# RWKV token mixing with gated convolution, then a top-4-of-32 expert layer

A Trainium2 kernel in raw Bass, and a series of changes to it. Each change is traced through the code, then its result is given.

SyncE streams the projection weights into a ring of buffers, and TensorE projects the normed input block by block into PSUM banks 0 to 3, from which ScalarE and VectorE take each block under `blk_done`, `blk_scaled`, `blk_shifted` and `blk_copied`. The RWKV part then handles four chunks of 64 tokens as two pairs: within a pair, chunk p works in PSUM banks `A[p]`, `B[p]` and `X[p]`, building the triangular inverse in `mE` and turning V, AA, Kt and mE. TensorE, VectorE and ScalarE each count their steps in `pe_l[p]`, `dve_l[p]` and `act_l[p]`, and the offsets NPE, ND and NA carry those counts into the second pair. A serial loop over the four chunks then updates the state through banks 0 to 3 and normalises the output. The output projection, the router, a loop over 32 experts and the final norm follow, all ordered by explicit semaphores.

## The inputs

The reference program's inputs, by name, type and shape:

~~~text
x: float32 [1, 256, 1024]
norm_mix_g: float32 [1, 1024]
w_in: float32 [1, 1024, 8480]
conv_w: float32 [1, 3, 1024]
shift_mu: float32 [1, 3360]
decay_w0: float32 [1, 1024]
decay_w2: float32 [1, 64, 1024]
iclr_a0: float32 [1, 1024]
iclr_a2: float32 [1, 64, 1024]
gate_g2: float32 [1, 160, 1024]
k_k: float32 [1, 1024]
k_a: float32 [1, 1024]
r_k: float32 [1, 16, 64]
ln_x_g: float32 [1, 1024]
ln_x_b: float32 [1, 1024]
w_out: float32 [1, 1024, 1024]
norm_ffn_g: float32 [1, 1024]
router_w: float32 [1, 1024, 32]
router_b: float32 [1, 32]
exp_w1: float32 [1, 32, 1024, 2048]
exp_b1: float32 [1, 32, 2048]
exp_w2: float32 [1, 32, 1024, 1024]
exp_b2: float32 [1, 32, 1024]
norm_final_g: float32 [1024]
~~~

## The kernel

This version passes the check below. Parts that the changes do not touch are left out, as marked.

~~~python
from contextlib import ExitStack
import numpy as np
import concourse.bass as bass
from concourse import mybir
ALU = mybir.AluOpType
ACT = mybir.ActivationFunctionType
F32 = mybir.dt.float32
BF16 = mybir.dt.bfloat16
I32 = mybir.dt.int32
U32 = mybir.dt.uint32
AX_X = mybir.AxisListType.X
P = 128
T = 256
D = 1024
TT = T // P
KT = D // P
HEAD = 64
E = 32
TOP = 4
CAP = 64
NORM_EPS, GN_EPS = 1e-5, 64e-5
ALPHA, LIMIT = 1.702, 7.0
KAPPA = float(np.exp(-0.5))
FAR = 1.0e4
COL_GB, COL_GC, COL_XIN = 0, D, 2 * D
COL_R, COL_K, COL_V = 3 * D, 4 * D, 5 * D
COL_LORA = 6 * D
LORA = 288
COL_GATE_CONV = COL_LORA + LORA
COL_GATE_RWKV = COL_GATE_CONV + D
CHUNK = 512
NCH = T // HEAD
CONSTS = [("ident", P), ("above", P), ("head_ones", P), ("ones", P), ("slot", P), ("expert", E), ("pick", E),
# ... lines 34 to 39 left out
NCONST = _n
PARAMS = [("norm_mix_g", 8), ("mu_r", 8), ("mu_k", 8), ("mu_v", 8), ("mu_lora", 3), ("w0", 8), ("a0", 8),
# ... lines 42 to 46 left out
NPAR = _n
# ... lines 48 to 60 left out
def build(nc, x, w_in, w_out, norm_ffn_g, norm_final_g, w2, a2, g2, router_w, router_b,
          exp_w1, exp_b1, exp_w2, exp_b2, params, consts, out):
    with ExitStack() as ctx:
        def sb(name, shape, dt=F32):
            return ctx.enter_context(nc.sbuf_tensor(name, shape, dt))
        def sem(name):
            return ctx.enter_context(nc.semaphore(name))
# ... lines 68 to 74 left out
        Y = SW
# ... lines 76 to 91 left out
        C = lambda n, w=P: cst[:, C_AT[n]:C_AT[n] + w]
        pc = lambda n, m, h=P: par[0:h, P_AT[n] + m:P_AT[n] + m + 1]
        ps = [ctx.enter_context(nc.psum_tensor(f"ps{i}", [P, 512], F32)) for i in range(8)]
        UNIT = KT * HEAD
# ... lines 96 to 134 left out
        act_step = sem("act_step")
        pe_l = [sem(f"pe_l{i}") for i in range(2)]
        dve_l = [sem(f"dve_l{i}") for i in range(2)]
        act_l = [sem(f"act_l{i}") for i in range(2)]
        e1_made = [sem(f"e1_made{i}") for i in range(2)]
        z_done = sem("z_done")
# ... lines 141 to 178 left out
        round_ready = sem("round_ready")
        stream = [(w_in, COL_LORA, LORA)]
        for c0 in (COL_K, COL_R, COL_V, COL_GC, COL_XIN, COL_GB, COL_GATE_CONV, COL_GATE_RWKV):
            stream += [(w_in, c0, CHUNK), (w_in, c0 + CHUNK, CHUNK)]
        NIN = len(stream)
        stream += [(w_out, 0, CHUNK), (w_out, CHUNK, CHUNK)]
        LOADS = [n % 3 for n in range(NIN)] + [0, 1]
        def chunk(n):
            s = 2 * LOADS[n]
            return ring[:, s:s + 2, :].rearrange("p s c -> p (s c)").rearrange("p (k c) -> p k c", k=KT)
        def chunk_in(n):
            return slot_in[2 * LOADS[n]], 16 * LOADS[0:n + 1].count(LOADS[n])
        def buffer_before(n):
            return max(i for i in range(n) if LOADS[i] == LOADS[n])
        blocks = [(0, 0, P), (0, P, P), (0, 2 * P, 32)]
        for n in range(1, NIN):
            blocks += [(n, i * P, P) for i in range(CHUNK // P)]
        N_SHIFT = 27
        def blocks_until(n):
            last = max(i for i, blk in enumerate(blocks) if blk[0] == n)
            return last + 1 + (3 * KT if last >= N_SHIFT else 0)
        NPE, ND, NA = 21, 15, 13
        def flat_ring(i):
            return ring[:, i]
        def shifted(b):
            n, _, h = blocks[b]
            if b < 3:
                return CS[0:h, b, :]
            return (Kt, R, V)[(b - 3) // 8][:, (b - 3) % 8, :]
        SLOT = [8, 9, 10, 11, 4, 5, 6, 7, 0, 1, 2, 3]
        HB = flat(i_XN).rearrange("p (t d) -> p t d", t=TT)
        HN = flat(i_CS).rearrange("p (t d) -> p t d", t=TT)
        HNT = arr(flat(i_TMP))
        H3 = work[:, i_GC:i_GC + 2].rearrange("p a n -> p (a n)")[:, 0:3072].bitcast(BF16).rearrange(
            "p (t s d) -> p t s d", t=TT, s=3)
        h3tmp = (flat(i_GB)[:, 1024:2048], left1[:])
        b1f = flat(i_XI)
        b1s = flat(i_G2)[:, 0:1024].bitcast(BF16)
        b1m = flat(i_G2)[0:3 * E, 1024:2048].bitcast(BF16)
        b2f = flat(i_XI)[0:3 * E, 0:1024]
        b2s = flat(i_G2)[0:3 * E, 1024:1536].bitcast(BF16)
        b2m = flat(i_G2)[0:3 * E, 1536:2048].bitcast(BF16)
        xe, glu, sig, lin = (flat(i_XI)[:, 512 * i:512 * i + 512] for i in range(4))
# ... lines 222 to 241 left out
        def _(sp):
# ... lines 243 to 245 left out
            sp.dma_start(par[:], params).then_inc(const_in, 16)
            for n, (w, c0, width) in enumerate(stream):
                if n >= 3:
                    sp.wait_ge(blk_done, blocks_until(buffer_before(n)))
# ... lines 250 to 257 left out
            def load_expert(e, it):
                for j in range(2):
                    sp.wait_ge(w_used, it * 12 + 4 * j + 4)
                    src = exp_w1[0, bass.ds(e, 1), j * 4 * P:(j + 1) * 4 * P, :].rearrange(
                        "a (p s) n -> p (a s n)", s=4)
                    dst = ring[:, SLOT[4 * j]:SLOT[4 * j] + 4, :].rearrange("p s n -> p (s n)")
                    sp.dma_start(dst, src).then_inc(expert_in[j], 16)
                for j in range(2):
                    sp.wait_ge(w_used, it * 12 + 2 * j + 10)
                    src = exp_w2[0, bass.ds(e, 1), j * 4 * P:(j + 1) * 4 * P, :].rearrange(
                        "a (p s) n -> p (a s n)", s=4)
                    dst = ring[:, SLOT[8 + 2 * j]:SLOT[8 + 2 * j] + 2, :].rearrange("p s n -> p (s n)")
                    sp.dma_start(dst, src).then_inc(expert_in[2 + j], 16)
            with sp.Fori(0, E) as e:
                load_expert(e, e)
# ... lines 273 to 285 left out
        def _(pe):
# ... lines 287 to 297 left out
            def bank_free(b):
                if b < 4:
                    pe.wait_ge(xn_ready, KT)
                elif b - 4 < N_SHIFT:
                    pe.wait_ge(blk_shifted, b - 3)
                else:
                    pe.wait_ge(blk_copied, b - 3 - N_SHIFT)
            def project(b, n, c0, width):
                bank_free(b)
                s, v = chunk_in(n)
                pe.wait_ge(s, v)
                for k in range(KT):
                    last = mm(ps[b % 4][0:width, 0:T], chunk(n)[:, k, c0:c0 + width], XN[:, k, :],
                              start=k == 0, stop=k == KT - 1)
                last.then_inc(blk_done, 1)
            def head_sums(src, banks):
                for i, b in enumerate(banks):
                    last = mm(ps[b][:, :], C("head_ones"), src[:, 512 * i:512 * i + 512], start=True, stop=True)
                last.then_inc(pe_sum, 1)
            for b in range(N_SHIFT):
                n, c0, width = blocks[b]
                project(b, n, c0, width)
            pe.wait_ge(lora_in, 64)
            pe.wait_ge(lora_act, 3)
            b = N_SHIFT
            for kind in range(3):
                for m in range(KT):
                    bank_free(b)
                    o, cs = ps[b % 4][:, 0:T], slice(m * P, (m + 1) * P)
                    if kind == 0:
                        last = mm(o, flat(i_GB)[0:64, cs], CS[0:64, 0, :], start=True, stop=True)
# ... lines 329 to 334 left out
                    b += 1
            for i in range(N_SHIFT, len(blocks)):
                n, c0, width = blocks[i]
                project(b, n, c0, width)
                b += 1
                if i == N_SHIFT + 7:
                    pe.wait_ge(dve_step, 1)
                    head_sums(flat(i_TMP), (4, 5, 6, 7))
                if i == N_SHIFT + 23:
                    pe.wait_ge(dve_step, 4)
                    head_sums(flat(i_BON), (4, 5, 6, 7))
            rows = lambda q: slice(HEAD * q, HEAD * q + HEAD)
            cols = lambda m: slice(HEAD * m, HEAD * m + HEAD)
            toks = lambda c: slice(HEAD * c, HEAD * c + HEAD)
            def product(bank, lhs, rhs, opens=None, closes=None):
                for m in range(KT):
                    for q in range(2):
                        o, a, b_ = ps[bank][rows(q), cols(m)], lhs(q, m), rhs(q, m)
                        if opens is None:
                            last = mm(o, a, b_, start=True, stop=True)
                        else:
                            last = mm(o, a, b_, start=opens and m == 0, stop=closes, skip_group_check=True)
                return last
            def turn(bank, src):
                for m in range(KT):
                    for q in range(2):
                        last = mm(ps[bank][rows(q), cols(m)], src(q, m), C("ident64", 64)[rows(q)], start=True, stop=True)
                return last
            def turn_apart(banks, src):
                for m in range(KT):
                    for q in range(2):
                        last = nc.tensor.transpose(ps[banks[q]][0:HEAD, cols(m)], src(q, m), C("ident64", 64)[rows(q)])
                return last
            heads = lambda t, c: (lambda q, m: t[rows(q), m, toks(c)])
            mat = lambda t: (lambda q, m: t[rows(q), cols(m)])
            state = lambda c: (lambda q, m: st[rows(q), c % 2, m, :])
            pe.wait_ge(dve_step, 5)
            for pair in range(2):
                A, B, X = (4, 6), (5, 7), (0, 1)
                chunks = (2 * pair, 2 * pair + 1)
                n_d, n_a = pair * ND, pair * NA
                for p, c in enumerate(chunks):
                    if pair:
                        pe.wait_ge(dve_l[p], n_d)
                    product(A[p], heads(AA, c), heads(KK, c)).then_inc(pe_l[p], 1)
                    product(B[p], heads(KK, c), heads(AA, c)).then_inc(pe_l[p], 1)
                for p, c in enumerate(chunks):
                    pe.wait_ge(dve_l[p], n_d + 1)
                    product(A[p], heads(AA, c), heads(R, c)).then_inc(pe_l[p], 1)
                    pe.wait_ge(dve_l[p], n_d + 3)
                    product(B[p], heads(Kt, c), heads(KK, c)).then_inc(pe_l[p], 1)
                for p, c in enumerate(chunks):
                    pe.wait_ge(dve_l[p], n_d + 4)
                    product(A[p], mat(mAT[p]), mat(mA[p])).then_inc(pe_l[p], 1)
                    pe.wait_ge(dve_l[p], n_d + 5)
                    product(B[p], heads(Kt, c), heads(R, c)).then_inc(pe_l[p], 1)
                if pair == 0:
                    pe.wait_ge(dve_step, 6)
                for p, c in enumerate(chunks):
                    pe.wait_ge(act_l[p], n_a + 1)
                    pe.wait_ge(e1_made[p], pair + 1)
                    product(A[p], mat(mA2[p]), mat(mE1[p])).then_inc(pe_l[p], 1)
                    pe.wait_ge(dve_l[p], n_d + 6)
                    pe.wait_ge(blk_copied, len(blocks) + 24 - N_SHIFT)
                    turn_apart((B[p], X[p]), heads(V, c)).then_inc(pe_l[p], 1)
                for n, src in ((8, AA), (9, Kt)):
                    for p, c in enumerate(chunks):
                        pe.wait_ge(dve_l[p], n_d + n - 1)
                        product(A[p], mat(mA2[p]), mat(mE[c])).then_inc(pe_l[p], 1)
                        pe.wait_ge(act_l[p], n_a + 2 * n - 13)
                        turn_apart((B[p], X[p]), heads(src, c)).then_inc(pe_l[p], 1)
                for lv in range(3):
                    for p, c in enumerate(chunks):
                        pe.wait_ge(dve_l[p], n_d + 9 + 2 * lv)
                        if lv == 0:
                            pe.wait_ge(act_l[p], n_a + 7)
                        turn_apart((A[p], X[p]), mat(mE[c])).then_inc(pe_l[p], 1)
                        product(B[p], mat(mL[p]), mat(mE[c])).then_inc(pe_l[p], 1)
                    for p, c in enumerate(chunks):
                        pe.wait_ge(act_l[p], n_a + 9 + 2 * lv)
                        pe.wait_ge(dve_l[p], n_d + 10 + 2 * lv)
                        product(A[p], mat(mPT[p]), mat(mP[p])).then_inc(pe_l[p], 1)
            Z, U, S_, Y_ = 0, 1, 2, 3
            def turn_y(c):
                pe.wait_ge(y_normed, c + 1)
                if c >= 2:
                    pe.wait_ge(merged, c - 1)
                turn(6 + c % 2, mat(yt[c % 2])).then_inc(y_turned, 1)
            pe.wait_ge(blk_copied, len(blocks) + 24 - N_SHIFT)
            last = product(Z, mat(mAK[0]), heads(V, 0), True, True)
            last.then_inc(z_done, 1)
            for p in range(2):
                pe.wait_ge(dve_l[p], 2 * ND)
            for c in range(NCH):
                if c:
                    pe.wait_ge(s_taken, c)
                    product(Z, heads(KK, c), state(c), False, True).then_inc(z_done, 1)
                if c >= 2:
                    turn_y(c - 2)
                if c < NCH - 1:
                    product(S_, heads(Kt, c), heads(V, c), True, False)
                pe.wait_ge(z_taken, c + 1)
                product(U, mat(mE[c]), mat(zb)).then_inc(u_made, 1)
                if c:
                    pe.wait_ge(y_taken, c)
                product(Y_, mat(mRK[c]), heads(V, c), True, False)
                if c:
                    product(Y_, heads(R, c), state(c), False, False)
                pe.wait_ge(u_taken, c + 1)
                if c < NCH - 1:
                    product(S_, heads(AA, c), mat(ub), False, True).then_inc(s_made, 1)
                    product(Z, mat(mAK[c + 1]), heads(V, c + 1), True, False)
                product(Y_, mat(mRB[c]), mat(ub), False, True).then_inc(y_made, 1)
            pe.wait_ge(y_made, NCH)
            pe.sem_inc(w_used, 8)
            OUT = ((4, 5), (0, 1))
            def out_product(t, half, k0, n=4):
                s, v = chunk_in(NIN + half)
                pe.wait_ge(s, v)
                for k in range(k0, k0 + n):
                    last = mm(ps[OUT[t][half]][:, :], Y[:, k, t * P:(t + 1) * P], chunk(NIN + half)[:, k, :],
                              start=k == 0, stop=k == KT - 1)
                return last
            def turn_hn(t):
                pe.wait_ge(dve_h, 2 + 2 * t)
                for k in range(KT):
                    last = nc.tensor.transpose(ps[(2, 6)[t] + k // 4][:, (k % 4) * P:(k % 4) * P + P],
                                               HN[:, t, k * P:(k + 1) * P], C("ident"))
                    if k % 4 == 3:
                        last.then_inc(pe_h, 1)
            def route(t):
                pe.wait_ge(act_h, 3 + 3 * t)
                for k in range(KT):
                    last = mm(ps[4 + t][:, 0:E], HNT[:, k, t * P:(t + 1) * P], rw[:, k, :],
                              start=k == 0, stop=k == KT - 1)
                last.then_inc(pe_h, 1)
# ... lines 471 to 492 left out
            def every_fourth(k):
                return slice(4 * P * (k // 4) + k % 4, 4 * P * (k // 4 + 1), 4)
            def gather():
                for k in range(KT):
                    for t in range(TT):
                        for s in range(3):
                            last = mm(ps[6][:, k * CAP:(k + 1) * CAP], H3[:, t, s, every_fourth(k)],
                                      sel[:, t, :], start=t + s == 0, stop=t + s == 3)
                last.then_inc(gathered, 1)
            def combine(count):
                pe.wait_ge(y_ready, count)
                for t in range(TT):
                    for half in range(2):
                        last = mm(ps[2 * t + half][:, :], gts[64 * half:64 * half + 64, t * P:(t + 1) * P],
                                  yb[64 * half:64 * half + 64, :], start=False, stop=False, skip_group_check=True)
                last.then_inc(combined, 1)
# ... lines 509 to 569 left out
        def _(act):
# ... lines 571 to 578 left out
            for k in range(KT):
                act.wait_ge(xt_done, k + 1)
                af(XN[:, k, :], ps[k % 4][:, 0:T], ACT.Copy, scale=pc("norm_mix_g", k)).then_inc(xn_ready, 1)
            act.wait_ge(dve_rms, 3)
            for b in range(N_SHIFT):
                h = blocks[b][2]
                act.wait_ge(blk_done, b + 1)
                af(shifted(b), ps[b % 4][0:h, 0:T], ACT.Copy, scale=inv[0:h, b:b + 1]).then_inc(blk_scaled, 1)
                if b == 2:
                    act.wait_ge(blk_shifted, 3)
# ... lines 589 to 592 left out
            act.wait_ge(xt_done, KT)
            b = N_SHIFT
            for kind, dst in enumerate((SW, AA, G, GC, XI, GB, G1, G2)):
                for m in range(KT):
                    act.wait_ge(blk_done, b + 1)
                    o, i = dst[:, m, :], ps[b % 4][:, 0:T]
                    if kind == 0:
                        af(o, i, ACT.Sigmoid, bias=pc("w0", m)).then_inc(blk_copied, 1)
                    elif kind == 1:
                        af(o, i, ACT.Sigmoid, bias=pc("a0", m)).then_inc(blk_copied, 1)
                    elif kind < 6:
                        af(o, i, ACT.Copy).then_inc(blk_copied, 1)
                    else:
                        af(o, i, ACT.Sigmoid).then_inc(blk_copied, 1)
                    b += 1
                if kind == 3:
                    act.wait_ge(dve_step, 2)
                    af(flat(i_TMP), flat(i_TMP), ACT.Sqrt).then_inc(act_step, 1)
                if kind == 4:
                    act.wait_ge(dve_step, 3)
                    af(flat(i_SW), flat(i_SW), ACT.Exp, scale=-KAPPA).then_inc(act_step, 1)
                    af(flat(i_TMP), flat(i_CS), ACT.Exp, scale=-KAPPA).then_inc(act_step, 1)
                    act.wait_ge(act_step, 3)
                    af(flat(i_CS), flat(i_CS), ACT.Exp, scale=KAPPA).then_inc(act_step, 1)
                    af(dec[:], dec[:], ACT.Exp, scale=-KAPPA).then_inc(act_step, 1)
            act.wait_ge(act_step, 5)
            af(gn[:, 0, 0, 0:1], col[:, 31:32], ACT.Sqrt).then_inc(act_step, 1)
            act.dma_start(rw, router_w[0].rearrange("(k p) e -> p k e", p=P)).then_inc(late_in, 16)
            act.dma_start(rb, router_b[0:1, :].partition_broadcast(P)).then_inc(late_in, 16)
            rows = lambda q: slice(HEAD * q, HEAD * q + HEAD)
            toks = lambda c: slice(HEAD * c, HEAD * c + HEAD)
            by_m = lambda t: t.rearrange("p (m n) -> p m n", m=KT)
            for pair in range(2):
                A, B, X = (4, 6), (5, 7), (0, 1)
                chunks = (2 * pair, 2 * pair + 1)
                for p in range(2):
                    act.wait_ge(pe_l[p], pair * NPE + 5)
                    af(mA2[p], ps[A[p]][:, :], ACT.Copy).then_inc(act_l[p], 1)
                for k, dst in ((8, V), (10, AA), (12, Kt)):
                    for p, c in enumerate(chunks):
                        act.wait_ge(pe_l[p], pair * NPE + k)
                        for q, bank in enumerate((B[p], X[p])):
                            af(dst[rows(q), :, toks(c)], by_m(ps[bank][0:HEAD, :]), ACT.Copy).then_inc(act_l[p], 1)
                for lv in range(3):
                    for p in range(2):
                        act.wait_ge(pe_l[p], pair * NPE + 13 + 3 * lv)
                        for q, bank in enumerate((A[p], X[p])):
                            af(mPT[p][rows(q), :], ps[bank][0:HEAD, :], ACT.Copy).then_inc(act_l[p], 1)
                if pair == 0:
                    act.wait_ge(factors_ready, 5)
                    for s in range(3):
                        act.dma_start(b1f[E * s:E * s + E, :], exp_b1[0]).then_inc(b1_in, 16)
            def take_z(c):
                act.wait_ge(z_done, c + 1)
                af(zb[:], ps[0][:, :], ACT.Copy).then_inc(z_taken, 1)
            def take_u(c):
                act.wait_ge(u_made, c + 1)
                af(ub[:], ps[1][:, :], ACT.Copy).then_inc(u_taken, 1)
            def square_y(c):
                act.wait_ge(y_centred, c + 1)
                af(sq, yt[c % 2], ACT.Square).then_inc(y_squared, 1)
            def root_y(c):
                act.wait_ge(y_var, c + 1)
                af(gn[:, c % 2, 2, :], gn[:, c % 2, 1, :], ACT.Sqrt, scale=1.0 / HEAD,
                   bias=col[:, 31:32]).then_inc(y_root, 1)
            for c in range(NCH):
                take_z(c)
                if c:
                    square_y(c - 1)
# ... lines 662 to 664 left out
                if c == 1:
                    act.wait_ge(b1_split, 7)
                    for s in range(3):
                        act.dma_start(b2f[E * s:E * s + E, :], exp_b2[0]).then_inc(b2_in, 16)
                    act.wait_ge(dve_l[1], 2 * ND)
                    act.dma_start(gffn, norm_ffn_g[0:1, :].partition_broadcast(P)).then_inc(late_in, 16)
                    act.dma_start(gfin, norm_final_g.partition_broadcast(P)).then_inc(late_in, 16)
# ... lines 672 to 674 left out
            root_y(NCH - 1)
            def root_of_squares(t, src, dst, ready, n, signal):
                act.wait_ge(ready, n)
                af(HN[:, t, :], HB[:, t, :], ACT.Square, accum_out=col[:, src + t:src + t + 1]).then_inc(act_chain, 1)
                squares[0] += 1
                act.wait_ge(act_chain, squares[0])
                af(col[:, dst + t:dst + t + 1], col[:, src + t:src + t + 1], ACT.Sqrt, scale=1.0 / D,
                   bias=col[:, 30:31]).then_inc(signal, 1)
            squares = [0]
            def part(s_, t):
                if s_ == 0:
                    act.wait_ge(dve_h, 2 + 2 * t)
                else:
                    act.wait_ge(h3_left, 2 * (s_ - 1) + t + 1)
                af(H3[:, t, s_, :], HN[:, t, :] if s_ == 0 else h3tmp[t], ACT.Copy).then_inc(h3_cast, 1)
            for t in range(TT):
                root_of_squares(t, 8, 12, dve_h, 1 + 2 * t, act_h)
                for half in range(2):
                    act.wait_ge(pe_h, 3 * t + half + 1)
                    af(HNT[:, 4 * half:4 * half + 4, t * P:(t + 1) * P],
                       ps[(2, 6)[t] + half][:, :].rearrange("p (k n) -> p k n", k=4), ACT.Copy).then_inc(act_h, 1)
                part(0, t)
            for t in range(TT):
# ... lines 698 to 703 left out
            act.wait_ge(gathered, 1)
            af(xe, ps[6][:, :], ACT.Copy).then_inc(xe_ready, 1)
            act.wait_ge(rounds_in, 1)
            n_rounds = act.value_load(rounds[0:1, 0:1], min_val=1, max_val=4)
            with act.Fori(0, n_rounds) as r:
                with act.Fori(0, E) as e:
# ... lines 710 to 712 left out
                    act.wait_ge(gathered, it + 2)
                    af(xe, ps[6][:, :], ACT.Copy).then_inc(xe_ready, 1)
                    act.wait_ge(act_turned, it + 1)
                    af(actT, ps[4][:, :], ACT.Copy).then_inc(at_ready, 1)
            for t in range(TT):
                root_of_squares(t, 16, 20, dve_h, 8 + t, act_h)
        @block.gpsimd
        def _(pool):
# ... lines 721 to 723 left out
            def first_e(pair):
                for p in range(2):
                    pool.wait_ge(pe_l[p], pair * NPE + 5)
                    ptt(by_m(mE1[p]), by_m(mAT[p]), C("ident64", 64).unsqueeze(1).to_broadcast([P, KT, HEAD]),
                        ALU.add).then_inc(e1_made[p], 1)
            per_feature = lambda name: par[:, P_AT[name]:P_AT[name] + KT].unsqueeze(2).to_broadcast([P, KT, T])
            first_e(0)
            pool.wait_ge(dve_step, 6)
            pool.wait_ge(blk_copied, 8 * KT)
            ptt(G, G, G2, ALU.mult).then_inc(factors_ready, 1)
            ptt(BON, BON, per_feature("ln_b"), ALU.add).then_inc(factors_ready, 1)
# ... lines 735 to 774 left out
        def _(v):
            tt, ts, stt, cp = nc.vector.tensor_tensor, nc.vector.tensor_scalar, nc.vector.scalar_tensor_tensor, nc.vector.tensor_copy
            linked = [0]
            def link(ins):
                linked[0] += 1
                ins.then_inc(dve_chain, 1)
                v.wait_ge(dve_chain, linked[0])
            def per_feature(name, n=T):
                return par[:, P_AT[name]:P_AT[name] + KT].unsqueeze(2).to_broadcast([P, KT, n])
            def root_mean(src, dst, signal):
                ts(col[:, dst:dst + 2], col[:, src:src + 2], 1.0 / D, NORM_EPS, ALU.mult, ALU.add).then_inc(signal, 1)
            nc.vector.memset(col[:, 30:31], NORM_EPS)
            link(nc.vector.memset(col[:, 31:32], GN_EPS))
# ... lines 788 to 800 left out
            v.sem_inc(dve_rms, 1)
            for b in range(N_SHIFT):
                h = blocks[b][2]
                mu = pc("mu_lora", b, h) if b < 3 else pc(("mu_k", "mu_r", "mu_v")[(b - 3) // 8], (b - 3) % 8)
                v.wait_ge(blk_scaled, b + 1)
                o = shifted(b)
                stt(o[:, 1:T], ps[b % 4][0:h, 0:T - 1], mu, o[:, 1:T], ALU.mult, ALU.add).then_inc(blk_shifted, 1)
            v.wait_ge(blk_shifted, N_SHIFT)
            link(tt(KK, Kt, per_feature("k_k"), ALU.mult))
            tt(TMP, KK, KK, ALU.mult).then_inc(dve_step, 1)
            v.wait_ge(blk_copied, 3 * KT)
            link(nc.vector.memset(flat(i_BON), 1.0))
            link(nc.vector.memset(flat(i_BON).rearrange("p (c t) -> p c t", t=HEAD)[:, :, 0:1], 0.0))
            link(nc.vector.tensor_tensor_scan(flat(i_CS), flat(i_BON), flat(i_SW), 0.0, ALU.mult, ALU.add))
            cs4 = flat(i_CS).rearrange("p (m c t) -> p m c t", m=KT, c=NCH)
            link(cp(cm[:], cs4[:, :, :, HEAD // 2 - 1]))
            link(cp(ce[:], cs4[:, :, :, HEAD - 1]))
            link(tt(dec[:], ce[:, :, 0:NCH - 1], cm[:, :, 0:NCH - 1], ALU.subtract))
            link(tt(dec[:], dec[:], cm[:, :, 1:NCH], ALU.add))
            cs3 = flat(i_CS).rearrange("p (c t) -> p c t", t=HEAD)
            link(tt(cs3, cs3, cm[:].rearrange("p m c -> p (m c)").unsqueeze(2).to_broadcast([P, NCH * KT, HEAD]), ALU.subtract))
            link(tt(SW, CS, SW, ALU.subtract))
            v.wait_ge(pe_sum, 1)
# ... lines 824 to 844 left out
            for i in range(4):
                s_ = slice(512 * i, 512 * i + 512)
                last = tt(flat(i_BON)[:, s_], ps[4 + i][:, :], flat_ring(10)[:, s_], ALU.mult)
            link(last)
            v.sem_inc(dve_step, 1)
            v.wait_ge(blk_copied, 5 * KT)
            link(tt(GC, GC, XI, ALU.mult))
            link(tt(XI, GC, per_feature("conv2"), ALU.mult))
            for back, name in ((1, "conv1"), (2, "conv0")):
                for m in range(KT):
                    last = stt(XI[:, m, back:], GC[:, m, 0:T - back], pc(name, m), XI[:, m, back:], ALU.mult, ALU.add)
                link(last)
            v.wait_ge(blk_copied, 6 * KT)
            link(tt(XI, XI, GB, ALU.mult))
            v.wait_ge(blk_copied, 7 * KT)
            link(tt(XI, XI, G1, ALU.mult))
            v.sem_inc(dve_step, 1)
            by_m = lambda t: t.rearrange("p (m n) -> p m n", m=KT)
            mask = lambda n: C(n, 64).unsqueeze(1).to_broadcast([P, KT, HEAD])
            toks = lambda c: slice(HEAD * c, HEAD * c + HEAD)
            def masked(dst, bank, name, p):
                tt(by_m(dst), by_m(ps[bank][:, :]), mask(name), ALU.mult).then_inc(dve_l[p], 1)
            for pair in range(2):
                A, B, X = (4, 6), (5, 7), (0, 1)
                chunks = (2 * pair, 2 * pair + 1)
                at = lambda p, k: v.wait_ge(pe_l[p], pair * NPE + k)
                for p, c in enumerate(chunks):
                    at(p, 1)
                    masked(mAT[p], A[p], "above8", p)
                    at(p, 2)
                    masked(mA[p], B[p], "below8", p)
                    masked(mL[p], B[p], "below64", p)
                for p, c in enumerate(chunks):
                    at(p, 3)
                    masked(mRB[c], A[p], "above_eq64", p)
                    at(p, 4)
                    masked(mAK[c], B[p], "above64", p)
                for p, c in enumerate(chunks):
                    at(p, 6)
                    masked(mRK[c], B[p], "above_eq64", p)
                for k in (7, 9, 11):
                    for p, c in enumerate(chunks):
                        at(p, k)
                        tt(mE[c], mE1[p], ps[A[p]][:, :], ALU.add).then_inc(dve_l[p], 1)
                for lv, name in enumerate(("pair8", "pair16", "pair32")):
                    for p, c in enumerate(chunks):
                        at(p, 14 + 3 * lv)
                        masked(mP[p], B[p], name, p)
                    for p, c in enumerate(chunks):
                        at(p, 15 + 3 * lv)
                        tt(mE[c], mE[c], ps[A[p]][:, :], ALU.add).then_inc(dve_l[p], 1)
            def advance(c):
                v.wait_ge(s_made, c + 1)
                new, old = st[:, (c + 1) % 2], st[:, c % 2]
                fade = dec[:, :, c:c + 1].to_broadcast([P, KT, HEAD])
                got = by_m(ps[2][:, :])
                if c:
                    link(tt(new, old, got, ALU.add))
                    got = new
                tt(new, got, fade, ALU.mult).then_inc(s_taken, 1)
            stat = lambda c, i: gn[:, c % 2, i, :]
            wide = lambda t: t.unsqueeze(2).to_broadcast([P, KT, HEAD])
            def centre(c):
                v.wait_ge(y_made, c + 1)
                link(nc.vector.tensor_reduce(stat(c, 0), by_m(ps[3][:, :]), AX_X, ALU.add))
                stt(by_m(yt[c % 2]), wide(stat(c, 0)), -1.0 / HEAD, by_m(ps[3][:, :]), ALU.mult, ALU.add).then_inc(y_centred, 1)
                v.wait_ge(y_centred, c + 1)
                v.sem_inc(y_taken, 1)
            def spread(c):
                v.wait_ge(y_squared, c + 1)
                nc.vector.tensor_reduce(stat(c, 1), by_m(sq), AX_X, ALU.add).then_inc(y_var, 1)
                v.wait_ge(y_root, c + 1)
                link(nc.vector.reciprocal(stat(c, 3), stat(c, 2)))
                tt(by_m(yt[c % 2]), by_m(yt[c % 2]), wide(stat(c, 3)), ALU.mult).then_inc(y_normed, 1)
            def merge(c):
                v.wait_ge(y_turned, c + 1)
                v.wait_ge(factors_ready, 5)
                link(tt(Y[:, :, toks(c)], by_m(ps[6 + c % 2][:, :]), G[:, :, toks(c)], ALU.mult))
                tt(Y[:, :, toks(c)], Y[:, :, toks(c)], BON[:, :, toks(c)], ALU.add).then_inc(merged, 1)
            advance(0)
            centre(0)
# ... lines 926 to 938 left out
            OUT = ((4, 5), (0, 1))
# ... lines 940 to 986 left out
            def pick_rows(e):
                tt(sel[:], C("slot", CAP).unsqueeze(1).to_broadcast([P, TT, CAP]),
                   rk[:, :, bass.ds(e, 1)].to_broadcast([P, TT, CAP]), ALU.is_equal).then_inc(sel_ready, 1)
            def pick_gates(e):
                for t in range(TT):
                    ts(gsel[:, t, :], C("slot"), rk[:, t, bass.ds(e, 1)], gw[:, t, bass.ds(e, 1)],
                       ALU.is_equal, ALU.mult).then_inc(gsel_ready, 1)
            def pick_bias(e):
                ts(oh[:], C("ones", CAP)[0:3 * E], cst[0:3 * E, bass.ds(e + C_AT["pick"], 1)], None,
                   ALU.mult).then_inc(oh_ready, 1)
# ... lines 997 to 1035 left out
_DIRECT = ["x", "w_in", "w_out", "norm_ffn_g", "norm_final_g", "decay_w2", "iclr_a2", "gate_g2", "router_w",
           "router_b", "exp_w1", "exp_b1", "exp_w2", "exp_b2"]
def kernel(**inputs):
# ... lines 1039 to 1050 left out
    args = [nc.dram_tensor(f"in_{n}", a.shape, mybir.dt.from_np(a.dtype), kind="ExternalInput").ap()
            for n, a in arrays.items()]
    args.append(nc.dram_tensor("out_0", (1, T, D), F32, kind="ExternalOutput").ap())
# ... lines 1054 to 1057 left out
~~~

## The check

Each version is built for the chip and then run in the instruction-level simulator with its race detector on. The run must end, and the outputs must be finite and agree with the reference within bounds. A version can fail by a data race (a PSUM bank conflict among them), a semaphore race, a deadlock, NaN or inf, wrong values, a read of memory that it has not written, or a refusal by the build. The simulator fills memory that was never written with NaN and refuses most reads of bytes that still belong to an earlier tile.

## Change 1, to the kernel above

~~~diff
--- before.py
+++ after.py
@@ -197,7 +197,7 @@
         def blocks_until(n):
             last = max(i for i, blk in enumerate(blocks) if blk[0] == n)
             return last + 1 + (3 * KT if last >= N_SHIFT else 0)
-        NPE, ND, NA = 21, 15, 13
+        NPE, ND, NA = 21, 15, 7
         def flat_ring(i):
             return ring[:, i]
         def shifted(b):
@@ -360,17 +360,12 @@
                     for q in range(2):
                         last = mm(ps[bank][rows(q), cols(m)], src(q, m), C("ident64", 64)[rows(q)], start=True, stop=True)
                 return last
-            def turn_apart(banks, src):
-                for m in range(KT):
-                    for q in range(2):
-                        last = nc.tensor.transpose(ps[banks[q]][0:HEAD, cols(m)], src(q, m), C("ident64", 64)[rows(q)])
-                return last
             heads = lambda t, c: (lambda q, m: t[rows(q), m, toks(c)])
             mat = lambda t: (lambda q, m: t[rows(q), cols(m)])
             state = lambda c: (lambda q, m: st[rows(q), c % 2, m, :])
             pe.wait_ge(dve_step, 5)
             for pair in range(2):
-                A, B, X = (4, 6), (5, 7), (0, 1)
+                A, B = (4, 6), (5, 7)
                 chunks = (2 * pair, 2 * pair + 1)
                 n_d, n_a = pair * ND, pair * NA
                 for p, c in enumerate(chunks):
@@ -395,23 +390,22 @@
                     pe.wait_ge(e1_made[p], pair + 1)
                     product(A[p], mat(mA2[p]), mat(mE1[p])).then_inc(pe_l[p], 1)
                     pe.wait_ge(dve_l[p], n_d + 6)
-                    pe.wait_ge(blk_copied, len(blocks) + 24 - N_SHIFT)
-                    turn_apart((B[p], X[p]), heads(V, c)).then_inc(pe_l[p], 1)
+                    turn(B[p], heads(V, c)).then_inc(pe_l[p], 1)
                 for n, src in ((8, AA), (9, Kt)):
                     for p, c in enumerate(chunks):
                         pe.wait_ge(dve_l[p], n_d + n - 1)
                         product(A[p], mat(mA2[p]), mat(mE[c])).then_inc(pe_l[p], 1)
-                        pe.wait_ge(act_l[p], n_a + 2 * n - 13)
-                        turn_apart((B[p], X[p]), heads(src, c)).then_inc(pe_l[p], 1)
+                        pe.wait_ge(act_l[p], n_a + n - 6)
+                        turn(B[p], heads(src, c)).then_inc(pe_l[p], 1)
                 for lv in range(3):
                     for p, c in enumerate(chunks):
                         pe.wait_ge(dve_l[p], n_d + 9 + 2 * lv)
+                        turn(A[p], mat(mE[c])).then_inc(pe_l[p], 1)
                         if lv == 0:
-                            pe.wait_ge(act_l[p], n_a + 7)
-                        turn_apart((A[p], X[p]), mat(mE[c])).then_inc(pe_l[p], 1)
+                            pe.wait_ge(act_l[p], n_a + 4)
                         product(B[p], mat(mL[p]), mat(mE[c])).then_inc(pe_l[p], 1)
                     for p, c in enumerate(chunks):
-                        pe.wait_ge(act_l[p], n_a + 9 + 2 * lv)
+                        pe.wait_ge(act_l[p], n_a + 5 + lv)
                         pe.wait_ge(dve_l[p], n_d + 10 + 2 * lv)
                         product(A[p], mat(mPT[p]), mat(mP[p])).then_inc(pe_l[p], 1)
             Z, U, S_, Y_ = 0, 1, 2, 3
@@ -619,11 +613,10 @@
             af(gn[:, 0, 0, 0:1], col[:, 31:32], ACT.Sqrt).then_inc(act_step, 1)
             act.dma_start(rw, router_w[0].rearrange("(k p) e -> p k e", p=P)).then_inc(late_in, 16)
             act.dma_start(rb, router_b[0:1, :].partition_broadcast(P)).then_inc(late_in, 16)
-            rows = lambda q: slice(HEAD * q, HEAD * q + HEAD)
             toks = lambda c: slice(HEAD * c, HEAD * c + HEAD)
             by_m = lambda t: t.rearrange("p (m n) -> p m n", m=KT)
             for pair in range(2):
-                A, B, X = (4, 6), (5, 7), (0, 1)
+                A, B = (4, 6), (5, 7)
                 chunks = (2 * pair, 2 * pair + 1)
                 for p in range(2):
                     act.wait_ge(pe_l[p], pair * NPE + 5)
@@ -631,13 +624,11 @@
                 for k, dst in ((8, V), (10, AA), (12, Kt)):
                     for p, c in enumerate(chunks):
                         act.wait_ge(pe_l[p], pair * NPE + k)
-                        for q, bank in enumerate((B[p], X[p])):
-                            af(dst[rows(q), :, toks(c)], by_m(ps[bank][0:HEAD, :]), ACT.Copy).then_inc(act_l[p], 1)
+                        af(dst[:, :, toks(c)], by_m(ps[B[p]][:, :]), ACT.Copy).then_inc(act_l[p], 1)
                 for lv in range(3):
                     for p in range(2):
                         act.wait_ge(pe_l[p], pair * NPE + 13 + 3 * lv)
-                        for q, bank in enumerate((A[p], X[p])):
-                            af(mPT[p][rows(q), :], ps[bank][0:HEAD, :], ACT.Copy).then_inc(act_l[p], 1)
+                        af(mPT[p], ps[A[p]][:, :], ACT.Copy).then_inc(act_l[p], 1)
                 if pair == 0:
                     act.wait_ge(factors_ready, 5)
                     for s in range(3):
@@ -865,7 +856,7 @@
             def masked(dst, bank, name, p):
                 tt(by_m(dst), by_m(ps[bank][:, :]), mask(name), ALU.mult).then_inc(dve_l[p], 1)
             for pair in range(2):
-                A, B, X = (4, 6), (5, 7), (0, 1)
+                A, B = (4, 6), (5, 7)
                 chunks = (2 * pair, 2 * pair + 1)
                 at = lambda p, k: v.wait_ge(pe_l[p], pair * NPE + k)
                 for p, c in enumerate(chunks):
~~~

The change turns V, AA, Kt and mE with `turn` into one bank instead of `turn_apart` into two, makes each ScalarE evacuation one copy, drops a `blk_copied` wait, and renumbers the `act_l` waits with NA at 7. Two things are to be checked: whether every `act_l` threshold equals the count after the copy it must follow, and whether `turn` leaves both halves on the partitions the full-height copies read.

ScalarE adds to `act_l[p]` once for `mA2[p]`, once each for V, AA and Kt, and once per level for `mPT[p]`: 1 + 3 + 3 = 7, the new NA. `n_a + n - 6` is 2 before AA's turn, after V's copy from `B[p]`, and 3 before Kt's, after AA's. `n_a + 4` puts Kt's copy before `product(B[p], mat(mL[p]), mat(mE[c]))`. `n_a + 5 + lv` gives 5, 6, 7 before `mPT[p]` is read and `A[p]` rewritten. V's turn waits for VectorE's sixth step, the read of `B[p]` for mRK; mE's turn waits `n_d + 9 + 2 * lv`, the last add from `A[p]`.

`turn` writes `ps[bank][rows(q), cols(m)]`: q = 0 fills partitions 0 to 63, q = 1 fills 64 to 127, and eight m fill 512 columns. `af(dst[:, :, toks(c)], by_m(ps[B[p]][:, :]), ACT.Copy)` reads exactly those, after counts 8, 10 and 12 of `pe_l[p]`.

The dropped `blk_copied` wait guarded banks 0 and 1, which this loop no longer touches; the same wait still precedes the first product into bank Z.

Verdict: it passes the check.

Result: the version passed the check.

## Change 2, to the kernel above

~~~diff
--- before.py
+++ after.py
@@ -197,7 +197,7 @@
         def blocks_until(n):
             last = max(i for i, blk in enumerate(blocks) if blk[0] == n)
             return last + 1 + (3 * KT if last >= N_SHIFT else 0)
-        NPE, ND, NA = 21, 15, 13
+        NPE, ND, NA = 21, 15, 7
         def flat_ring(i):
             return ring[:, i]
         def shifted(b):
~~~

The change sets NA, the per-pair offset that TensorE adds to its `act_l` waits, from 13 to 7 and alters nothing else. Two things are to be checked: whether NA equals the number of `act_l[p]` increments ScalarE makes in one pair, and whether in the second pair each TensorE write to `B[p]` and `X[p]` and each read of `mPT[p]` still follows its ScalarE copy.

In one pair ScalarE adds to `act_l[p]` once for `mA2[p]`, twice each for V, AA and Kt, one per q, and twice in each of three levels for `mPT[p]`: 1 + 6 + 6 = 13. NA is 7. Pair 0 has `n_a` = 0, and its last wait, `n_a + 9 + 2 * lv`, brings TensorE to 13. In pair 1 every wait is six short: AA's turn into `B[p]` and `X[p]` asks for 10 where V's copies end at 16, and the first read of `mPT[p]` asks for 16 instead of 22.

An earlier line in TensorE's program meets the shortage first. `pe.wait_ge(act_l[p], n_a + 1)` asks for 8 with 13 already counted, so it passes at once. Pair 1's `af(mA2[p], ps[A[p]][:, :], ACT.Copy)` is count 14 and starts only at `pe_l[p]` = 26. The remaining guard, `e1_made[p]`, comes from Pool's add on `mAT[p]`, and in `first_e` that add waits for `pe_l[p]`, not for ScalarE's copy.

So `product(A[p], mat(mA2[p]), mat(mE1[p]))` reads `mA2[p]` with nothing ordering it after that write. It also overwrites `A[p]` under the copy's read.

Verdict: it fails with a data race.

Result: the version failed with a data race.

~~~text
RaceCondition: Single-core race (core 0)
READ(work) without proper synchronization with prior op WRITE(work) which is Activation instruction #143, but this READ is only synchronized with Activation instructions through #139.
Prior Instruction I-3524 : ACT Activation wait:S[pe_l0]>=26 out=[dt.float32@work_set+9216:[[20480, 128], [1, 512]]] in=[dt.float32@ps4_set:[[512, 128], [1, 512]], 0, 1, 0] func=ActivationFunctionType.Copy  update:S[act_l0]++1
Current Instruction I-1892 :  PE Matmult wait:S[e1_made0]>=2 out=[dt.float32@ps4_set:[[512, 64], [1, 64]]] in=[dt.float32@work_set+8192:[[20480, 64], [1, 64]], dt.float32@work_set+9216:[[20480, 64], [1, 64]]] start_tensor_calc=True stop_tensor_calc=True tile_size=(64, 64) tile_position=(0, 0) 
~~~

## Change 3, to the kernel above

~~~diff
--- before.py
+++ after.py
@@ -395,14 +395,13 @@
                     pe.wait_ge(e1_made[p], pair + 1)
                     product(A[p], mat(mA2[p]), mat(mE1[p])).then_inc(pe_l[p], 1)
                     pe.wait_ge(dve_l[p], n_d + 6)
-                    pe.wait_ge(blk_copied, len(blocks) + 24 - N_SHIFT)
-                    turn_apart((B[p], X[p]), heads(V, c)).then_inc(pe_l[p], 1)
+                    turn(B[p], heads(V, c)).then_inc(pe_l[p], 1)
                 for n, src in ((8, AA), (9, Kt)):
                     for p, c in enumerate(chunks):
                         pe.wait_ge(dve_l[p], n_d + n - 1)
                         product(A[p], mat(mA2[p]), mat(mE[c])).then_inc(pe_l[p], 1)
-                        pe.wait_ge(act_l[p], n_a + 2 * n - 13)
-                        turn_apart((B[p], X[p]), heads(src, c)).then_inc(pe_l[p], 1)
+                        pe.wait_ge(act_l[p], n_a + n - 6)
+                        turn(B[p], heads(src, c)).then_inc(pe_l[p], 1)
                 for lv in range(3):
                     for p, c in enumerate(chunks):
                         pe.wait_ge(dve_l[p], n_d + 9 + 2 * lv)
~~~

The change makes TensorE turn V, AA and Kt with `turn` into `B[p]`, drops the `blk_copied` wait before V's turn and renumbers two `act_l` waits; mE's turn and ScalarE's copies stay. Two things are to be checked: whether the `X[p]` banks hold the second halves that ScalarE copies into V, AA and Kt, and whether `n_a + n - 6` covers every read of `B[p]` before its rewrite.

With `turn`, V's second half lands on partitions 64 to 127 of `B[p]`, and `X[p]` is not written. ScalarE's loop is unchanged: after `pe_l[p]` reaches 8 it copies `ps[bank][0:HEAD, :]` for `bank` in `(B[p], X[p])`. For chunk 0 the q = 0 copy reads bank 5, fully filled. The q = 1 copy reads all 512 columns of bank 0. In the lines printed, bank 0 has so far been filled by the projections through `ps[b % 4][0:width, 0:T]` and `ps[b % 4][:, 0:T]`, and T is 256. Columns 256 to 511 are unwritten, since the turn of mE into `X[p]` and the products into bank Z come later in TensorE's program. The copy reads unwritten PSUM, and the columns that are filled hold a projection block instead of V.

For `B[p]`, AA's turn waits for 2, V's copy from that bank. Kt's turn waits for 3, though AA's copy from `B[p]` is count 4, so that rewrite is unordered. It comes second: count 3 on `act_l[0]` is the completion of the very copy that reads bank 0.

Verdict: it reads memory that it has not written, or goes out of bounds.

Result: the version read memory that it had not written, or went out of bounds.

~~~text
RuntimeError: Attempt to read data for psum tensor ps0 (id: 1) accessed memory that's partially uninitialized
~~~
